# A change to a kernel

A Trainium2 kernel in raw Bass. Each change is traced through the code before it is run; then its result is given, and at the end why.

## The inputs

From the reference program:

~~~python
D_MODEL = 1024
BATCH = 1
SEQ = 1024
DEPTH = 2
DEC_BATCH = 1
DEC_SEQ = 64
PAST_LEN = 512
CHUNK = 64
WIDTH_A = 512
WIDTH_B = 512
MIX_WIDTH = WIDTH_A + WIDTH_B
SSM_GROUP_CH = 16
SSM_GROUPS = WIDTH_A // SSM_GROUP_CH
SSM_STATE = 64
POOL_WINDOWS = (2, 4, 8, 16)
POOL_GROUPS = len(POOL_WINDOWS)
POOL_GROUP_CH = WIDTH_B // POOL_GROUPS
POOL_HIST = max(POOL_WINDOWS) - 1
D_FF = 4 * D_MODEL
RMS_EPS = 1e-5
DT_MIN = 1e-3
DT_MAX = 1e-1
kernel_name = "s5_pool_hybrid_stream_step"
_drawn_inputs = setup_inputs
def setup_inputs(seed: int = 0) -> dict:
    key = jax.random.key(seed)
    ks = jax.random.split(key, 24)
    f32 = jnp.float32
    nrm = lambda k, s, sc: jax.random.normal(k, s, f32) * sc
    n_idx = jnp.arange(SSM_STATE, dtype=f32)
    lam_re = -0.5 + 0.01 * jax.random.normal(ks[5], (DEPTH, SSM_GROUPS, SSM_STATE), f32)
    lam_im = math.pi * n_idx[None, None, :] + 0.01 * jax.random.normal(ks[6], (DEPTH, SSM_GROUPS, SSM_STATE), f32)
    log_dt = jax.random.uniform(ks[7], (DEPTH, SSM_GROUPS), f32, math.log(DT_MIN), math.log(DT_MAX))
    return {
        "x_prompt": nrm(ks[0], (BATCH, SEQ, D_MODEL), 1.0),
        "x_sample": nrm(ks[1], (DEC_BATCH, DEC_SEQ, D_MODEL), 1.0),
        "state_ssm_re": nrm(ks[2], (DEPTH, DEC_BATCH, SSM_GROUPS, SSM_STATE), 0.1),
        "state_ssm_im": nrm(ks[3], (DEPTH, DEC_BATCH, SSM_GROUPS, SSM_STATE), 0.1),
        "state_pool": nrm(ks[4], (DEPTH, DEC_BATCH, POOL_HIST, WIDTH_B), 1.0),
        "g_mix": 1.0 + nrm(ks[8], (DEPTH, D_MODEL), 0.02),
        "g_ffn": 1.0 + nrm(ks[9], (DEPTH, D_MODEL), 0.02),
        "w_in": nrm(ks[10], (DEPTH, D_MODEL, MIX_WIDTH), D_MODEL ** -0.5),
        "ssm_lambda_re": lam_re,
        "ssm_lambda_im": lam_im,
        "ssm_log_dt": log_dt,
        "ssm_b_re": nrm(ks[11], (DEPTH, SSM_GROUPS, SSM_STATE, SSM_GROUP_CH), (2 * SSM_GROUP_CH) ** -0.5),
        "ssm_b_im": nrm(ks[12], (DEPTH, SSM_GROUPS, SSM_STATE, SSM_GROUP_CH), (2 * SSM_GROUP_CH) ** -0.5),
        "ssm_c_re": nrm(ks[13], (DEPTH, SSM_GROUPS, SSM_GROUP_CH, SSM_STATE), (2 * SSM_STATE) ** -0.5),
        "ssm_c_im": nrm(ks[14], (DEPTH, SSM_GROUPS, SSM_GROUP_CH, SSM_STATE), (2 * SSM_STATE) ** -0.5),
        "ssm_d": nrm(ks[15], (DEPTH, WIDTH_A), 1.0),
        "w_glu": nrm(ks[16], (DEPTH, WIDTH_A, WIDTH_A), WIDTH_A ** -0.5),
        "w_pool": nrm(ks[17], (DEPTH, POOL_GROUPS, POOL_GROUP_CH, POOL_GROUP_CH), POOL_GROUP_CH ** -0.5),
        "pool_scale": 1.0 + nrm(ks[18], (DEPTH, WIDTH_B), 0.05),
        "w_out": nrm(ks[19], (DEPTH, MIX_WIDTH, D_MODEL), MIX_WIDTH ** -0.5),
        "w_ff1": nrm(ks[20], (DEPTH, D_MODEL, D_FF), D_MODEL ** -0.5),
        "w_ff2": nrm(ks[21], (DEPTH, D_FF, D_MODEL), D_FF ** -0.5),
        "g_final": 1.0 + nrm(ks[22], (D_MODEL,), 0.02),
    }
def setup_inputs(seed=0):
    import zlib
    import numpy as np
    out = dict(_drawn_inputs(seed))
    spreads = {}
    factors = {'ssm_lambda_re': 3.14, 'ssm_c_re': 3.127, 'ssm_c_im': 3.169, 'g_final': 2.815}
    for name, (base, spread) in spreads.items():
        noise = np.random.default_rng([zlib.crc32(name.encode()), seed]).standard_normal(out[name].shape)
        drawn = base * np.exp(spread * noise) if base else spread * noise
        out[name] = __import__('jax').numpy.asarray(drawn.astype(out[name].dtype))
    for name, factor in factors.items():
        out[name] = (out[name] * factor).astype(out[name].dtype)
    return out
~~~

## The kernel

This version passes the check below. Parts that the changes do not touch are left out, as marked.

~~~python
from contextlib import ExitStack
import numpy as np
import concourse.bass as bass
from concourse import mybir
F32 = mybir.dt.float32
F32R = mybir.dt.float32r
ALU = mybir.AluOpType
ACT = mybir.ActivationFunctionType
P = 128
DM = 1024
LAYERS = 2
SEQ, DSEQ = 1024, 64
BLK = 8
JP, JS = SEQ // BLK, DSEQ // BLK
J = JP + JS
JW = J + 1
T = BLK * J
KD = DM // P
KA = 4
DFF = 4 * DM
GROUPS, CH, ST = 32, 16, 64
GP = GROUPS // 2
EPS = 1e-5
CHUNKS = ((0, 3), (3, 6), (6, 8))
WIDE = 3 * J
B_WIN, B_WOB, B_GLU, B_WOA, B_FF = 0, 8, 12, 14, 18
# ... lines 27 to 31 left out
NM = 17
C_LRE, C_LIM, C_LDT = 0, 16, 32
C_M = 48
C_BRE = C_M + NM * GP
# ... lines 36 to 48 left out
def small_numbers():
    order = []
    def sums(phase):
        order.extend(("sum", phase, c) for c in range(3))
    def turns(l, q):
        order.extend(("turn", l, q, ri) for ri in range(2))
    def kernels(l, q):
# ... lines 56 to 61 stand in the diff
        if t < 6:
            turns(0, t - 2)
        if t in KERNEL_AFTER:
            kernels(0, KERNEL_AFTER[t])
    sums(1)
# ... lines 67 to 75 left out
def hybrid_trunk(nc, x_in, w_blocks, w_pool, prep_in, gain0, layer_in, dstate_in,
# ... lines 77 to 84 left out
    SM = small_numbers()
    with ExitStack() as ctx:
        base = ((nc.sbuf_base + 31) // 32) * 32
        words = (nc.sbuf_usable_end - base) // 4
        def at(name, offset, shape, dt=F32):
            assert offset + int(np.prod(shape[1:])) <= words, name
            return nc.alloc_sbuf_tensor_at(name, list(shape), dt, offset=base + 4 * offset)
        def sem(name):
            return ctx.enter_context(nc.semaphore(name))
# ... lines 94 to 103 left out
        H = KD * T
# ... lines 105 to 108 left out
        cy = at("carry_weights", 2 * H, [P, GP, 2, P])
        kin = at("intra_weights", 2 * H + 4096, [P, GROUPS, P])
        G = 3 * H
        ghi = at("hidden_high", G, [P, KA, T], F32R)
        glo = at("hidden_low", G + 4352, [P, KA, T], F32R)
        ublk = at("u_blocks", G, [P, GROUPS, J])
# ... lines 115 to 125 left out
        class Prep:
            def __init__(self, l):
# ... lines 128 to 132 left out
                self.pp = here("prep_in", [P, C_HIST])
                self.pwr = here("power_re", [P, NM, GP])
                self.pwi = here("power_im", [P, NM, GP])
                self.bbr = here("bbar_re", [P, GP, CH])
                self.bbi = here("bbar_im", [P, GP, CH])
                self.nci = here("minus_c_im", [P, GP, CH])
                self.phase = here("phasor", [P, 2, GP])
# ... lines 140 to 146 stand in the diff
                    self.kst = at("k_stage_0", A + 2176, [CH, 2, 4, P])
                    self.rot = rot
                    assert o + 1152 <= E + 8448
                else:
                    z = o
                    self.rot = at("rotations_1", o, [P, 2, 2, GP // 2, J])
                    self.rot_tmp = at("rot_products_1", o + 4352, [P, 2, 512])
# ... lines 154 to 167 left out
        A = R + 6144
        rms = at("rms", A, [P, T])
        late = at("dve_products_late", A, [P, 4, 4 * J])
        tr = at("work_r", A + 1088, [P, T])
        ts = at("work_s", A + 2176, [P, T])
        S = A + 3264
        ones = at("ones", S, [P, P])
# ... lines 175 to 177 left out
        eps_col = at("epsilon", S + 176, [P, 1])
        dd = at("d_and_init", S + 184, [P, ND])
        prep_of = [Prep(l) for l in range(LAYERS)]
        ps = [ctx.enter_context(nc.psum_tensor(f"tile{i}", [P, 3, 512], F32)) for i in range(2)]
        sm = [ctx.enter_context(nc.psum_tensor(f"small{i}", [P, 512], F32)) for i in range(2)]
# ... lines 183 to 187 left out
        small_done = sem("small_done")
        small_free = sem("small_free")
        carry_done = sem("carry_done")
        carry_free = sem("carry_free")
# ... lines 192 to 199 stand in the diff
        x_kept = sem("x_kept_s")
        rstd = sem("rstd")
        ones_set = sem("ones_set")
        dve = sem("dve_step")
        pp_in = sem("pp_in")
# ... lines 205 to 213 left out
        y_quart = sem("y_quart")
# ... lines 215 to 220 left out
        cy_out = sem("cy_out")
# ... lines 222 to 234 left out
        st_v = sem("st_v")
# ... lines 236 to 265 left out
            return l * NT + T_FF + 12 * cc + m
        def ff2_tile(l, cc, m):
# ... lines 268 to 274 stand in the diff
            def fetch(b):
                l, n = divmod(b, NB)
                if b > 1:
                    sp.wait_ge(wlo_made, b - 1)
                cc, n = divmod(n - B_FF, 8)
                if cc < 0 or n < KA:
                    src = w_blocks[b if cc < 0 else l * NB + B_FF + 16 * (cc // 2) + KA * (cc % 2) + n]
                    sp.dma_start(raw[:, b % 2, :], src).then_inc(raw_landed[b % 2], 16)
# ... lines 283 to 288 left out
            def store_u(l, q):
                sp.wait_ge(tile_free, l * NT + q + 1 + 2)
                sp.dma_start(ua_dram[q * P:(q + 1) * P].rearrange("a t j -> a (t j)"),
                             (tr, ts)[q % 2][:, :]).then_inc(ua_out, 16)
            def turn_u(l, q):
                sp.wait_ge(ua_out, 16 * (KA * l + q + 1))
                for tau in range(BLK):
                    sp.dma_start(ublk[CH * tau:CH * tau + CH, 8 * q:8 * q + 8, :],
                                 ua_dram[q * P:(q + 1) * P, tau, :].rearrange("(g c) j -> c g j", c=CH)
# ... lines 298 to 308 stand in the diff
                for b in range(2, B_FF + 2):
                    if 4 <= b < 8:
                        store_u(l, b - 4)
                    fetch(LB + b)
                    if b == 3:
                        sp.wait_ge(h_made, l * 16 + 8)
                        sp.dma_start(lp[:, :], layer_in[l]).then_inc(lp_in, 16)
                        sp.dma_start(ph[:, :], prep_in[l, :, C_HIST:NPP]).then_inc(ph_in, 16)
                        if l:
                            sp.wait_ge(x_kept, 16 * KD)
                        sp.dma_start(wp[:, :, :].rearrange("p k d -> p (k d)"), w_pool[l]).then_inc(wp_in, 16)
                    if 4 <= b < 8:
                        turn_u(l, b - 4)
                    if b == B_GLU + 1:
                        for q in range(4):
                            sp.wait_ge(ya_out[q], 16 * BLK * (l + 1))
                            sp.dma_start(ya[:, q, :], ya_dram[q * P:(q + 1) * P].rearrange("a t j -> a (t j)")
                                         ).then_inc(ya_in[q], 16)
                for b in range(B_FF + 2, NB + 2):
                    if LB + b < LAYERS * NB:
                        fetch(LB + b)
                    if l == 0 and b == B_FF + 2:
# ... lines 331 to 337 stand in the diff
                        sp.wait_ge(k_out, 256)
                        sp.dma_start(rot[:, :, :, :, :].rearrange("p h i g j -> p (h i g j)"), rot_dram).then_inc(rot_in, 16)
                        sp.dma_start(bt_all[:, :, :, :], bt_dram).then_inc(bt_in, 16)
        @block.tensor
        def _(pe):
            def products(tile, slot, col, k, xh, xl, first, last):
                for n, (wt, xt) in enumerate(((whi, xh), (whi, xl), (wlo, xh))):
                    lhs = wt[:, slot, col * P:(col + 1) * P]
                    for c, (a, b) in enumerate(CHUNKS):
                        mm = pe.matmul(ps[tile][:, c, 0:(b - a) * J], lhs, xt[:, k, a * J:b * J],
                                       start=(first and n == 0), stop=(last and n == 2))
                return mm
            def product(tile, slot, col0, n_k, xh, xl, ready=None, backwards=False):
                order = list(range(n_k))[::-1] if backwards else list(range(n_k))
                for k in order:
                    if ready:
                        ready(k)
                    mm = products(tile, slot, col0 + k, k, xh, xl, k == order[0], k == order[-1])
                mm.then_inc(tile_done, 1)
# ... lines 357 to 360 left out
            def small_at(n):
                pe.wait_ge(small_free, n + 1)
                return sm[n % 2]
# ... lines 364 to 378 stand in the diff
                for ri in range(2):
                    out = small_at(SM["turn", l, q, ri])
                    for g in range(4):
                        mm = pe.transpose(out[:, g * P:(g + 1) * P],
                                          d.xq[:, ri, g, :, :].rearrange("p t c -> p (t c)"),
                                          d.pp[:, C_ID:C_ID + P])
                    mm.then_inc(small_done, 1)
# ... lines 386 to 400 stand in the diff
                    pe.wait_ge(small_free, SM["turn", 0, q, 1] + 1 + 2)
                elif q == 0:
                    pe.wait_ge(bt_in, 16)
                for g in range(4):
# ... lines 405 to 412 stand in the diff
                    mm.then_inc(small_done, 1)
            pe.wait_ge(ones_set, 1)
            for l in range(LAYERS):
                LB, LT = l * NB, l * NT
                for t in range(KD):
                    tile_at(LT + t)
                    block_at(LB + t)
# ... lines 420 to 435 stand in the diff
                            drives(0, t - 3)
                        if 2 <= t < 6:
# ... lines 438 to 440 left out
                    elif 2 <= t < 6:
                        drives(1, t - 2)
                pe.wait_ge(wp_in, 16 * (l + 1))
                for i in range(KA):
# ... lines 445 to 447 left out
                    for c, (a, b) in enumerate(CHUNKS):
                        out = ps[i % 2][:, c, 0:(b - a) * J].rearrange("p (t j) -> p t j", j=J)
                        pe.matmul(out[:, :, 0:JP], wp[:, k, :], ub[:, k, a:b, 2:2 + JP], start=True, stop=True)
                        mm = pe.matmul(out[:, :, JP:J], wp[:, k, :], ub[:, k, a:b, JP + 4:J + 4],
                                       start=True, stop=True)
                    mm.then_inc(tile_done, 1)
# ... lines 454 to 458 left out
                def wob(n):
                    half_tile(B_WOB, T_WOB, n, ybh, ybl, None if n else
                              lambda k: pe.wait_ge(tile_free, LT + T_POOL + KA - k + 2), True)
                def carry(q):
                    if q == 0:
                        pe.wait_ge(small_free, SM["drive", l, GP - 1] + 1 + 2)
                        if l == 0:
                            pe.wait_ge(small_free, SM["kernel", 0, 3, 1] + 1 + 2)
# ... lines 467 to 499 stand in the diff
                    carry(2)
                    wob(4)
                    carry(3)
                    for n in range(5, 8):
                        wob(n)
# ... lines 505 to 508 left out
                pe.wait_ge(carry_free, l * GP + GP)
# ... lines 510 to 546 left out
        def _(act):
            act.sem_inc(small_free, 2)
# ... lines 549 to 555 left out
            def finish(m, phase, gain, keep):
                if m > 2:
                    act.wait_ge(sq_added, 7 * (phase - 1) + m - 2)
                dst = (tr, ts)[m % 2] if m else rms
                act.activation(dst[:, :], x[:, m, :], ACT.Square).then_inc(sq_made, 1)
                if gain is not None:
                    act.activation(hhi[:, m, :], x[:, m, :], ACT.Copy, scale=gain[:, m:m + 1]).then_inc(hhi_made, 1)
# ... lines 563 to 574 stand in the diff
                    act.activation(rms[:, a * J:b * J], sm[n % 2][:, 0:(b - a) * J], ACT.Sqrt,
                                   scale=1.0 / DM, bias=eps_col[:, :]).then_inc(small_free, 1)
            def turns(l, q):
                d = prep_of[l]
                if l == 0 and q:
                    act.wait_ge(small_done, SM["drive", 0, 4 * q - 1] + 1)
# ... lines 581 to 585 left out
                for ri in range(2):
                    n = SM["turn", l, q, ri]
                    act.wait_ge(small_done, n + 1)
                    act.activation(d.bt[:, :, ri, :], sm[n % 2][:, :].rearrange("p (g n) -> p g n", n=P),
                                   ACT.Copy).then_inc(small_free, 1)
            def kernels(l, q):
# ... lines 592 to 596 left out
                for gl in range(2):
                    n = SM["kernel", l, q, gl]
                    act.wait_ge(small_done, n + 1)
                    act.activation(d.kst[:, gl, :, :], sm[n % 2][0:CH, :].rearrange("p (g n) -> p g n", n=P),
                                   ACT.Copy).then_inc(small_free, 1)
            def drives(l, q):
                for g in range(4 * q, 4 * q + 4):
                    n = SM["drive", l, g]
                    act.wait_ge(small_done, n + 1)
                    act.activation(w[:, g, :, 0:J], sm[n % 2][:, 0:2 * J].rearrange("p (r j) -> p r j", j=J),
                                   ACT.Copy).then_inc(small_free, 1)
            def exponents(l):
                d = prep_of[l]
                act.wait_ge(pp_in, 16 * (l + 1))
                act.activation(d.q[:, 0, :], d.pp[:, C_LDT:C_LDT + GP], ACT.Exp).then_inc(prep_a, 1)
            def sines(l):
# ... lines 613 to 616 left out
                act.activation(d.k[:, :, :], d.r[:, :, :], ACT.Sin, scale=0.5).then_inc(prep_a, 1)
# ... lines 618 to 622 left out
            for m in range(KD):
                act.wait_ge(x_in_s[m], 16)
                act.activation(hhi[:, m, :], x[:, m, :], ACT.Copy, scale=g0[:, m:m + 1]).then_inc(hhi_made, 1)
# ... lines 626 to 633 stand in the diff
                LB, LT = l * NB, l * NT
                for t in range(KD):
# ... lines 636 to 657 left out
                def wob_ahead(i):
                    ahead(LB + B_WOB + i + 2, LT + T_WOB + 2 * i + 1)
                def carried(q):
                    for u in range(4 * q, 4 * q + 4):
                        act.wait_ge(carry_done, l * GP + u + 1)
                        g = 2 * (u - u % 2) + u % 2
                        act.activation(ublk[:, g:g + 3:2, :], sm[u % 2][:, 0:2 * J].rearrange("p (n j) -> p n j", j=J),
                                       ACT.Copy).then_inc(carry_free, 1)
                    act.wait_ge(carry_free, l * GP + 4 * q + 4)
                    for tau in range(BLK):
                        act.dma_start(ya_dram[q * P:(q + 1) * P, tau, :].rearrange("(g c) j -> c g j", c=CH),
                                      ublk[CH * tau:CH * tau + CH, 8 * q:8 * q + 8, :]).then_inc(ya_out[q], 16)
# ... lines 670 to 697 stand in the diff
                    for pt_, out in halves(ps[m % 2], (tr, ts)[m % 2][:, :]):
                        ins = act.activation(out, pt_, ACT.Sigmoid)
# ... lines 700 to 710 left out
                for cc in range(NC):
                    for m in range(KA):
                        n = ff1_tile(l, cc, m)
                        act.wait_ge(tile_free, n + 1 + 2)
                        act.activation(ghi[:, m, :], tr[:, :], ACT.Square).then_inc(ghi_made, 1)
# ... lines 716 to 743 left out
        def _(v):
# ... lines 745 to 755 left out
                                    ALU.subtract).then_inc(wlo_made, 1)
            def low_h(m, n, gain):
# ... lines 758 to 769 stand in the diff
                return ap.unsqueeze(1).broadcast_to([P, n, GP])
            def angles(l):
                d = prep_of[l]
                lre, lim = d.pp[:, C_LRE:C_LRE + GP], d.pp[:, C_LIM:C_LIM + GP]
                ms = d.pp[:, C_M:C_M + NM * GP].rearrange("p (m g) -> p m g", g=GP)
# ... lines 775 to 793 left out
            def discretised(l):
# ... lines 795 to 827 left out
                t0, t1 = (a[:, :, :].rearrange("p m g -> p (m g)")[:, 0:256].rearrange("p (g c) -> p g c", c=CH)
                          for a in (d.th, d.k))
                tt(d.bbr[:, :, :], qr, br, ALU.mult)
                tt(t0, qi, bi, ALU.mult)
                tt(d.bbi[:, :, :], qr, bi, ALU.mult)
                tt(t1, qi, br, ALU.mult)
                step.wait()
                tt(d.bbr[:, :, :], d.bbr[:, :, :], t0, ALU.subtract)
                tt(d.bbi[:, :, :], d.bbi[:, :, :], t1, ALU.add)
                v.tensor_scalar(d.nci[:, :, :], d.pp[:, C_CIM:C_CIM + 256].rearrange("p (g c) -> p g c", c=CH),
# ... lines 838 to 849 stand in the diff
                    step.wait()
                    tt(t0, a, fr, ALU.mult)
# ... lines 852 to 858 stand in the diff
                    for i in range(2):
                        step(v.tensor_copy(d.rot[:, :, i, :, 0:1],
                                           d.phase[:, i, :].rearrange("p (h g) -> p h g", h=2).unsqueeze(3)))
                    for n in (1, 2, 4, 8):
                        for h in range(2):
                            doubled(l, n, h)
                elif piece == 1:
                    for n in (16, 32):
                        for h in range(2):
# ... lines 868 to 874 stand in the diff
                        if i:
                            ins.then_inc(rot_made, 1)
                        else:
                            step(ins)
            def drive_weights(l, q):
                d = prep_of[l]
                if q:
                    v.wait_ge(small_done, SM["turn", l, q - 1, 1] + 1)
                if l and q == 0:
                    v.wait_ge(rot_out, 16)
                pr, pi = (t[:, 0:BLK, 4 * q:4 * q + 4].rearrange("p m g -> p g m").unsqueeze(3)
                          .broadcast_to([P, 4, BLK, CH]) for t in (d.pwr, d.pwi))
                br, bi = (t[:, 4 * q:4 * q + 4, :].unsqueeze(2).broadcast_to([P, 4, BLK, CH]) for t in (d.bbr, d.bbi))
                t0, t1 = (d.pt[:, i, 0:512].rearrange("p (g m c) -> p g m c", m=BLK, c=CH) for i in range(2))
                step.wait()
                tt(t0, pr, br, ALU.mult)
                tt(t1, pi, bi, ALU.mult)
                step.wait()
                tt(d.xq[:, 0, :, :, :], t0, t1, ALU.subtract)
                step.wait()
                tt(t0, pr, bi, ALU.mult)
                tt(t1, pi, br, ALU.mult)
                step.wait()
                v.tensor_tensor(d.xq[:, 1, :, :, :], t0, t1, ALU.add).then_inc(x_quart, 1)
                v.wait_ge(x_quart, l * 4 + q + 1)
            def carry_weights(l, q):
                d = prep_of[l]
                if q:
                    v.wait_ge(small_done, SM["kernel", l, q - 1, 1] + 1)
                    v.wait_ge(cy_out, 32 * (l * 4 + q))
                cr = d.pp[:, C_CRE:C_CRE + 256].rearrange("p (g c) -> p g c", c=CH)
                ci = d.pp[:, C_CIM:C_CIM + 256].rearrange("p (g c) -> p g c", c=CH)
                pr, pi = (t[:, BLK:2 * BLK + 1, 4 * q:4 * q + 4].rearrange("p m g -> p g m").unsqueeze(3)
                          .broadcast_to([P, 4, BLK + 1, CH]) for t in (d.pwr, d.pwi))
                t0, t1 = (d.pt[:, i, :].rearrange("p (g m c) -> p g m c", m=BLK + 1, c=CH) for i in range(2))
                ab = [[t[:, 4 * q:4 * q + 4, :].unsqueeze(2).broadcast_to([P, 4, BLK + 1, CH]) for t in pair]
                      for pair in ((cr, ci), (d.nci, cr))]
                step.wait()
                tt(t0, pr, ab[0][0], ALU.mult)
                tt(t1, pi, ab[0][1], ALU.mult)
                step.wait()
                tt(d.yq[:, 0, :, :, :], t0, t1, ALU.subtract)
                step.wait()
                tt(t0, pr, ab[1][0], ALU.mult)
                tt(t1, pi, ab[1][1], ALU.mult)
                step.wait()
                v.tensor_tensor(d.yq[:, 1, :, :, :], t0, t1, ALU.subtract).then_inc(y_quart, 1)
                v.wait_ge(y_quart, l * 4 + q + 1)
            def fix_kernel(l, q):
# ... lines 924 to 932 left out
                v.wait_ge(small_free, SM["kernel", l, q, 1] + 1 + 2)
# ... lines 934 to 973 left out
            def pre(l, q, tmp=scratch):
                v.wait_ge(small_free, SM["drive", l, 4 * q + 3] + 1 + 2)
                if l and q == 0:
                    v.wait_ge(rot_in, 16)
                if l == 0 and q % 2 == 0:
                    v.wait_ge(rot_made, q // 2 + 1)
                turned(q, -1, 0, tmp)
            def scan(l, q):
                if q == 0:
                    v.wait_ge(dd_in, 16 * (l + 1))
                step.wait()
                for g in range(4 * q, 4 * q + 4):
                    for ri in range(2):
                        step(v.tensor_tensor_scan(w[:, g, ri, 0:JP], rmag[:, g:g + 1].to_broadcast([P, JP]),
                                                  w[:, g, ri, 0:JP], 0.0, ALU.mult, ALU.add))
                        step(v.tensor_tensor_scan(w[:, g, ri, JP:J], rmag[:, g:g + 1].to_broadcast([P, JS]),
                                                  w[:, g, ri, JP:J], dd[:, D_INIT + ri * GP + g:D_INIT + ri * GP + g + 1],
                                                  ALU.mult, ALU.add))
            def post(l, q, tmp=late):
                turned(q, 1, 1, tmp)
                step.wait()
                g = slice(4 * q, 4 * q + 4)
                for s, j in enumerate((JP, J)):
                    step(v.tensor_copy(fin[:, s, :, g], w[:, g, :, j].rearrange("p g r -> p r g")))
                step.wait()
                step(v.memset(w[:, g, :, 0:1], 0.0))
                v.tensor_copy(w[:, g, :, JP],
                              dd[:, D_INIT:D_INIT + 2 * GP].rearrange("p (r g) -> p g r", r=2)[:, g, :]).then_inc(st_v, 1)
                v.wait_ge(st_v, l * 4 + q + 1)
                step.wait()
            v.memset(eps_col[:, :], EPS)
            v.memset(ones[:, :], 1.0).then_inc(ones_set, 1)
            v.memset(zero[:, :], 0.0).then_inc(zero_set, 1)
            angles(0)
            split_lo(0)
            v.wait_ge(const_in, 16)
# ... lines 1010 to 1020 stand in the diff
                    v.wait_ge(tile_done, LT + t + 1)
                    if t >= 2:
                        v.wait_ge(ua_out, 16 * (KA * l + t - 1))
                    for pt_, out, r in halves(ps[t % 2], (tr, ts)[t % 2][:, :], (rms[:, :],)):
# ... lines 1025 to 1027 left out
                def win_b(t):
                    k = KD - 1 - t
                    v.wait_ge(tile_done, LT + t + 1)
                    if l == 0 and t == KD - 1:
                        v.wait_ge(small_done, SM["turn", 0, 3, 1] + 1)
# ... lines 1033 to 1057 left out
                def add_to_x(n, m):
                    v.wait_ge(tile_done, n + 1)
                    for pt_, xt in halves(ps[n % 2], x[:, m, :]):
                        ins = v.tensor_tensor(xt, pt_, xt, ALU.add)
                    ins.then_inc(tile_free, 1)
                def wob(m):
                    v.wait_ge(x_back[m], 16 * (l + 1))
                    add_to_x(LT + T_WOB + m, m)
                    if m % 2 and m < 7:
                        split_lo(LB + B_WOB + m // 2 + 2)
# ... lines 1068 to 1076 stand in the diff
                    carry_weights(0, 0)
                    win_a(3)
                    drive_weights(0, 2)
# ... lines 1080 to 1087 stand in the diff
                    fix_kernel(0, 1)
                    pooled(0, 3)
                    win_b(6)
                    carry_weights(0, 3)
# ... lines 1092 to 1095 left out
                    fix_kernel(0, 3)
                    pooled(0, 0)
# ... lines 1098 to 1118 stand in the diff
                    win_a(0)
                    win_a(1)
                    win_a(2)
                    pre(1, 0)
                    scan(1, 0)
                    post(1, 0, scratch)
# ... lines 1125 to 1153 left out
                for m in range(KA):
                    v.wait_ge(sig_made, l * KA + m + 1)
                    v.tensor_tensor(ya[:, m, :], ya[:, m, :], (tr, ts)[m % 2][:, :], ALU.mult).then_inc(tile_free, 1)
# ... lines 1157 to 1166 left out
                for cc in range(NC):
                    for m in range(KA):
# ... lines 1169 to 1174 left out
                        v.tensor_tensor(ts[:, :], tr[:, :], tr[:, :], ALU.mult).then_inc(sq_v, 1)
                        split_lo(ff_block(l, cc, m) + 2)
                        h = (l * NC + cc) * KA + m + 1
                        v.wait_ge(sq_v, h)
# ... lines 1179 to 1195 stand in the diff
                        if m % 2:
                            split_lo(ff_block(l, cc, KA + m // 2) + 2)
                        if l == 0 and m == 6 and cc in PREP_CHUNKS:
                            fix_kernel(1, PREP_CHUNKS[cc])
# ... lines 1200 to 1206 left out
        def _(pool):
            def add_squares(phase):
                for m in range(1, KD):
                    pool.wait_ge(sq_made, 8 * phase + m + 1)
                    if m > 1:
                        pool.wait_ge(sq_added, 7 * (phase - 1) + m - 1)
                    pool.tensor_tensor(rms[:, :], rms[:, :], (tr, ts)[m % 2][:, :], ALU.add).then_inc(sq_added, 1)
# ... lines 1214 to 1217 left out
            def drive_weights_out(q):
                pool.wait_ge(small_free, SM["turn", 1, q, 1] + 1 + 2)
                pool.dma_start(bt_dram[:, 4 * q:4 * q + 4, :, :], prep_of[1].bt[:, :, :, :]).then_inc(bt_out, 16)
# ... lines 1221 to 1226 left out
            def kernels_out(l, q):
                pool.wait_ge(k_fixed, l * 4 + q + 1)
                for gl in range(2):
                    pool.dma_start(k_dram[l, :, 8 * q + gl:8 * q + 8:2, 112:240],
                                   prep_of[l].kst[:, gl, :, :]).then_inc(k_out, 16)
# ... lines 1232 to 1234 left out
            def carry_in(l):
                pool.wait_ge(tile_done, l * NT + KD)
                pool.wait_ge(cy_out, 128 * (l + 1))
                pool.dma_start(cy[:, :, :, :], cy_dram[l]).then_inc(cy_in, 16)
# ... lines 1239 to 1289 left out
def kernel(**inputs):
# ... lines 1291 to 1340 left out
    outs = {"y_t": (KD, P, T), "pool_t": (LAYERS, P, 128), "ssm_t": (LAYERS, P, 64)}
# ... lines 1342 to 1352 left out
~~~

## The check

Each version is built for the chip and then run in the instruction-level simulator with its race detector on. The run must end, and the outputs must be finite and agree with the reference within bounds. A version can fail by a data race, a semaphore race, a deadlock, NaN or inf, wrong values, a read of memory that it has not written, or a refusal by the build. The simulator fills memory that was never written with NaN and refuses most reads of bytes that still belong to an earlier tile.

## Change 1, to the kernel above

~~~diff
--- before.py
+++ after.py
@@ -56,6 +56,7 @@
         order.extend(("kernel", l, q, gl) for gl in range(2))
     def drives(l, q):
         order.extend(("drive", l, 4 * q + g) for g in range(4))
+    sums(0)
     for t in range(2, 8):
         if 3 <= t < 7:
             drives(0, t - 3)
@@ -140,7 +141,7 @@
                 self.diag = here("d_diagonal", [CH, 8, CH][:1] + [8 * CH])
                 if l == 0:
                     z = E
-                    self.rot_tmp = at("rot_products_0", o, [P, 2, 512])
+                    self.rot_tmp = at("rot_products_0", 4480, [P, 2, 512])
                     self.yq = at("y_quarter_0", o, [P, 2, 4, BLK + 1, CH])
                     self.xq, self.bt = xq0, stage0
                     self.pt = at("prep_products_0", 4480, [P, 2, 576])
@@ -192,8 +193,7 @@
         const_in = sem("const_in")
         x_in_s = [sem(f"x_in{i}") for i in range(KD)]
         sq_made = sem("sq_made")
-        sq_summed = sem("sq_summed")
-        roots_made = sem("roots_made")
+        first_added = sem("first_added")
         sq_added = sem("sq_added")
         hhi_made = sem("hhi_made")
         h_made = sem("h_made")
@@ -268,7 +268,7 @@
             return l * NT + T_FF + 12 * cc + KA + m
         def ff_block(l, cc, n):
             return l * NB + B_FF + 8 * cc + n
-        PREP_CHUNKS = {cc: cc - 1 for cc in range(1, 5)}
+        PREP_CHUNKS = {cc: cc - 2 for cc in range(2, 6)}
         block = ctx.enter_context(nc.Block())
         @block.sync
         def _(sp):
@@ -298,11 +298,14 @@
                                  ).then_inc(ublk_in[q], 16)
             def load_prep(l):
                 sp.dma_start(prep_of[l].pp[:, 0:C_BRE], prep_in[l, :, 0:C_BRE]).then_inc(pp_in, 16)
+                load_more(l)
+            def load_more(l):
                 sp.dma_start(prep_of[l].pp[:, C_BRE:], prep_in[l, :, C_BRE:C_HIST]).then_inc(bc_in, 16)
                 sp.dma_start(dd[:, :], dstate_in[l]).then_inc(dd_in, 16)
             sp.dma_start(g0[:, :], gain0).then_inc(const_in, 16)
-            load_prep(0)
+            sp.dma_start(prep_of[0].pp[:, 0:C_BRE], prep_in[0, :, 0:C_BRE]).then_inc(pp_in, 16)
             fetch(0)
+            load_more(0)
             fetch(1)
             for l in range(LAYERS):
                 LB, LT = l * NB, l * NT
@@ -331,7 +334,7 @@
                         sp.wait_ge(zlo_made, KA)
                         sp.wait_ge(st_v, 4)
                         load_prep(1)
-                    if l == 0 and b == B_FF + 8 * 6:
+                    if l == 0 and b == B_FF + 8 * 6 + 3:
                         sp.wait_ge(rot_out, 16)
                         sp.wait_ge(bt_out, 64)
                         sp.wait_ge(cy_out, 256)
@@ -364,15 +367,12 @@
             def sum_part(phase, c):
                 a, b = CHUNKS[c]
                 out = small_at(SM["sum", phase, c])
-                pe.wait_ge(sq_added, 7 * phase)
+                if phase:
+                    pe.wait_ge(sq_added, 7 * phase)
+                else:
+                    pe.wait_ge(first_added, KD - 1)
                 pe.matmul(out[:, 0:(b - a) * J], ones[:, :], rms[:, a * J:b * J],
                           start=True, stop=True).then_inc(small_done, 1)
-            def summed(m):
-                pe.wait_ge(sq_made, m + 1)
-                for c, (a, b) in enumerate(CHUNKS):
-                    mm = pe.matmul(ps[1][:, c, 0:(b - a) * J], ones[:, :], (rms, tr, ts)[m % 3][:, a * J:b * J],
-                                   start=(m == 0), stop=(m == KD - 1))
-                mm.then_inc(sq_summed, 1)
             def turns(l, q):
                 d = prep_of[l]
                 pe.wait_ge(x_quart, l * 4 + q + 1)
@@ -386,15 +386,16 @@
             def kernels(l, q):
                 d = prep_of[l]
                 pe.wait_ge(y_quart, l * 4 + q + 1)
-                for gl in range(2):
-                    out = small_at(SM["kernel", l, q, gl])
-                    rows = slice(ST * gl, ST * gl + ST)
-                    for g in range(4):
-                        for ri, b in enumerate((d.bbr, d.bbi)):
-                            mm = pe.matmul(out[0:CH, g * P:(g + 1) * P], b[rows, 4 * q + g, :],
+                outs = [small_at(SM["kernel", l, q, gl]) for gl in range(2)]
+                for g in range(4):
+                    for ri, b in enumerate((d.bbr, d.bbi)):
+                        for gl in range(2):
+                            rows = slice(ST * gl, ST * gl + ST)
+                            mm = pe.matmul(outs[gl][0:CH, g * P:(g + 1) * P], b[rows, 4 * q + g, :],
                                            d.yq[rows, ri, g, 0:BLK, :].rearrange("p t c -> p (t c)"),
                                            start=(ri == 0), stop=(ri == 1))
-                    mm.then_inc(small_done, 1)
+                            if g == 3 and ri == 1:
+                                mm.then_inc(small_done, 1)
             def drives(l, q):
                 pe.wait_ge(ublk_in[q], 16 * BLK * (l + 1))
                 if l == 0:
@@ -405,8 +406,8 @@
                     n = SM["drive", l, 4 * q + g]
                     out = small_at(n)
                     bt = stage0[:, g] if l == 0 else bt_all[:, 4 * q + g]
-                    for gl in range(2):
-                        for ri in range(2):
+                    for ri in range(2):
+                        for gl in range(2):
                             mm = pe.matmul(out[ST * gl:ST * gl + ST, ri * J:(ri + 1) * J],
                                            bt[:, ri, ST * gl:ST * gl + ST],
                                            ublk[:, 2 * (4 * q + g) + gl, :], start=True, stop=True)
@@ -420,16 +421,11 @@
                     def ready(k):
                         if t == 0:
                             pe.wait_ge(h_made, l * 16 + k + 1)
-                        if l and t == 1 and k == 1:
-                            sum_part(2, 0)
-                            sum_part(2, 1)
-                        if l and t == 1 and k == 4:
-                            sum_part(2, 2)
-                        if l == 0 and t == 0 and k:
-                            summed(k - 1)
-                    if l == 0 and t == 1:
-                        summed(KD - 1)
-                        pe.wait_ge(roots_made, 3)
+                        if t == 1 and k == 1:
+                            sum_part(2 * l, 0)
+                            sum_part(2 * l, 1)
+                        if t == 1 and k == 4:
+                            sum_part(2 * l, 2)
                     product(t % 2, t % 2, 0, KD, hhi, hlo, ready)
                     if l == 0:
                         if 3 <= t < 7:
@@ -467,33 +463,38 @@
                         pe.wait_ge(kin_in, 16 * BLK * (l + 1))
                         pe.wait_ge(cy_in, 16 * (l + 1))
                     pe.wait_ge(st_v, l * 4 + q + 1)
-                    for u in range(4 * q, 4 * q + 4):
-                        if u >= 2:
-                            pe.wait_ge(carry_free, l * GP + u - 1)
-                        gl = u % 2
-                        rows = slice(ST * gl, ST * gl + ST)
+                    for u in range(4 * q, 4 * q + 4, 2):
+                        for gl in range(2):
+                            if u:
+                                pe.wait_ge(carry_free, l * GP + u + gl - 1)
+                            for i in range(2):
+                                pe.matmul(sm[gl][:, i * J:(i + 1) * J], kin[:, 2 * (u + i) + gl, :],
+                                          ublk[:, 2 * (u + i) + gl, :], start=(i == 0), stop=False)
                         for i in range(2):
-                            g = u - gl + i
-                            out = sm[gl][:, i * J:(i + 1) * J]
-                            pe.matmul(out, kin[:, 2 * g + gl, :], ublk[:, 2 * g + gl, :], start=True, stop=False)
-                            pe.matmul(out, cy[rows, g, 0, :], w[rows, g, 0, 0:J], start=False, stop=False)
-                            mm = pe.matmul(out, cy[rows, g, 1, :], w[rows, g, 1, 0:J], start=False, stop=True)
-                        mm.then_inc(carry_done, 1)
+                            for ri in range(2):
+                                for gl in range(2):
+                                    rows = slice(ST * gl, ST * gl + ST)
+                                    mm = pe.matmul(sm[gl][:, i * J:(i + 1) * J], cy[rows, u + i, ri, :],
+                                                   w[rows, u + i, ri, 0:J], start=False, stop=(i == 1 and ri == 1))
+                                    if i == 1 and ri == 1:
+                                        mm.then_inc(carry_done, 1)
                 if l == 0:
-                    for n in range(4):
-                        wob(n)
+                    wob(0)
+                    wob(1)
+                    wob(2)
                     carry(0)
+                    wob(3)
+                    wob(4)
                     carry(1)
-                    wob(4)
+                    wob(5)
                     carry(2)
-                    wob(5)
                     carry(3)
                     wob(6)
                     wob(7)
                 else:
                     wob(0)
+                    wob(1)
                     carry(0)
-                    wob(1)
                     carry(1)
                     wob(2)
                     wob(3)
@@ -563,12 +564,6 @@
                 if keep is not None:
                     act.dma_start(keep, x[:, m, :]).then_inc(x_kept, 16)
             def roots(phase):
-                if phase == 0:
-                    act.wait_ge(sq_summed, KD)
-                    for c, (a, b) in enumerate(CHUNKS):
-                        act.activation(rms[:, a * J:b * J], ps[1][:, c, 0:(b - a) * J], ACT.Sqrt,
-                                       scale=1.0 / DM, bias=eps_col[:, :]).then_inc(roots_made, 1)
-                    return
                 for c, (a, b) in enumerate(CHUNKS):
                     n = SM["sum", phase, c]
                     act.wait_ge(small_done, n + 1)
@@ -626,8 +621,8 @@
                 if m == 0:
                     sines(0)
                 if m > 2:
-                    act.wait_ge(sq_summed, m - 2)
-                act.activation((rms, tr, ts)[m % 3][:, :], x[:, m, :], ACT.Square).then_inc(sq_made, 1)
+                    act.wait_ge(first_added, m - 2)
+                act.activation(((tr, ts)[m % 2] if m else rms)[:, :], x[:, m, :], ACT.Square).then_inc(sq_made, 1)
             split_hi(1)
             act.wait_ge(ones_set, 1)
             for l in range(LAYERS):
@@ -670,28 +665,35 @@
                 def gelus(q):
                     act.wait_ge(ya_in[q], 16 * (l + 1))
                     act.activation(ya[:, q, :], ya[:, q, :], ACT.Gelu_apprx_tanh).then_inc(gelu_made, 1)
+                def z(q):
                     act.wait_ge(gelu_made, l * KA + q + 1)
-                    if q == 0:
-                        act.wait_ge(st_v, l * 4 + 4)
                     act.activation(zhi[:, q, :], ya[:, q, :], ACT.Copy).then_inc(z_made, 1)
                 if l == 0:
                     wob_ahead(0)
+                    carried(0)
                     wob_ahead(1)
+                    carried(1)
+                    gelus(0)
+                    wob_ahead(2)
+                    carried(2)
+                    carried(3)
+                else:
+                    wob_ahead(0)
                     carried(0)
                     carried(1)
-                    carried(2)
-                    wob_ahead(2)
-                    carried(3)
-                else:
-                    carried(0)
-                    wob_ahead(0)
-                    carried(1)
                     wob_ahead(1)
+                    gelus(0)
                     carried(2)
                     carried(3)
                     wob_ahead(2)
-                for q in range(4):
-                    gelus(q)
+                act.wait_ge(st_v, l * 4 + 4)
+                gelus(1)
+                z(0)
+                gelus(2)
+                z(1)
+                gelus(3)
+                z(2)
+                z(3)
                 wob_ahead(3)
                 for m in range(KA):
                     act.wait_ge(tile_done, LT + T_GLU + m + 1)
@@ -758,12 +760,14 @@
                 v.wait_ge(hhi_made, n + 1)
                 v.scalar_tensor_tensor(hlo[:, m, :], x[:, m, :], gain[:, m:m + 1], f32(hhi[:, m, :]),
                                        ALU.mult, ALU.subtract).then_inc(h_made, 1)
+            def add_first(m):
+                v.wait_ge(sq_made, m + 1)
+                if m > 1:
+                    v.wait_ge(first_added, m - 1)
+                v.tensor_tensor(rms[:, :], rms[:, :], (tr, ts)[m % 2][:, :], ALU.add).then_inc(first_added, 1)
             def inverse(phase):
                 for c, (a, b) in enumerate(CHUNKS):
-                    if phase:
-                        v.wait_ge(small_free, SM["sum", phase, c] + 1 + 2)
-                    else:
-                        v.wait_ge(roots_made, c + 1)
+                    v.wait_ge(small_free, SM["sum", phase, c] + 1 + 2)
                     v.reciprocal(rms[:, a * J:b * J], rms[:, a * J:b * J]).then_inc(rstd, 1)
                 v.wait_ge(rstd, 3 * phase + 3)
             def over(ap, n):
@@ -838,12 +842,12 @@
                                 -1.0, None, ALU.mult).then_inc(tables_made, 1)
                 step.wait()
                 v.wait_ge(tables_made, l + 1)
-            def doubled(l, n, h):
+            def doubled(l, n, h, tmp=None):
                 d = prep_of[l]
                 r = d.rot[:, h]
                 nh = 2 if h == slice(0, 2) else 1
                 r = d.rot if nh == 2 else d.rot[:, h:h + 1]
-                t0, t1 = (d.rot_tmp[:, i, 0:nh * 8 * n].rearrange("p (h g j) -> p h g j", h=nh, j=n) for i in range(2))
+                t0, t1 = ((d.rot_tmp if tmp is None else tmp)[:, i, 0:nh * 8 * n].rearrange("p (h g j) -> p h g j", h=nh, j=n) for i in range(2))
                 fr, fi = (r[:, :, i, :, n - 1:n].broadcast_to([P, nh, 8, n]) for i in range(2))
                 sr, si = (r[:, :, i, :, 0:n] for i in range(2))
                 for ri, (a, b, op) in enumerate(((sr, si, ALU.subtract), (si, sr, ALU.add))):
@@ -852,7 +856,7 @@
                     tt(t1, b, fi, ALU.mult)
                     step.wait()
                     tt(r[:, :, ri, :, n:2 * n], t0, t1, op)
-            def rotations(l, piece):
+            def rotations(l, piece, tmp=None):
                 d = prep_of[l]
                 if piece == 0:
                     step.wait()
@@ -868,7 +872,7 @@
                             doubled(l, n, h)
                 else:
                     h = piece - 2
-                    doubled(l, 64, h)
+                    doubled(l, 64, h, tmp)
                     step.wait()
                     for i in range(2):
                         ins = v.tensor_copy(d.rot[:, h, i, :, JP:J], d.rot[:, h, i, :, 0:JS])
@@ -1010,11 +1014,11 @@
             for m in range(KD):
                 v.wait_ge(x_in_s[m], 16)
                 low_h(m, m, g0)
-                if m == 3:
-                    discretised(0)
+                if m > 1:
+                    add_first(m - 1)
+            add_first(KD - 1)
             split_lo(1)
-            rotations(0, 0)
-            rotations(0, 1)
+            discretised(0)
             for l in range(LAYERS):
                 LB, LT = l * NB, l * NT
                 def win_a(t):
@@ -1068,9 +1072,9 @@
                 if l == 0:
                     inverse(0)
                     win_a(0)
-                    rotations(0, 2)
+                    rotations(0, 0)
                     win_a(1)
-                    rotations(0, 3)
+                    rotations(0, 1)
                     drive_weights(0, 0)
                     win_a(2)
                     drive_weights(0, 1)
@@ -1080,8 +1084,7 @@
                     carry_weights(0, 1)
                     fix_kernel(0, 0)
                     win_b(4)
-                    pre(0, 0)
-                    scan(0, 0)
+                    rotations(0, 2)
                     drive_weights(0, 3)
                     win_b(5)
                     carry_weights(0, 2)
@@ -1098,21 +1101,26 @@
                     v.wait_ge(lp_in, 16)
                     for i in range(KA):
                         y_b(i)
+                    pre(0, 0, late)
+                    scan(0, 0)
+                    wob(0)
+                    post(0, 0)
+                    wob(1)
                     pre(0, 1, late)
                     scan(0, 1)
-                    post(0, 0)
+                    wob(2)
                     post(0, 1)
-                    wob(0)
+                    rotations(0, 3, late)
+                    wob(3)
                     pre(0, 2, late)
+                    wob(4)
                     scan(0, 2)
-                    wob(1)
                     post(0, 2)
-                    wob(2)
+                    wob(5)
                     pre(0, 3, late)
                     scan(0, 3)
-                    wob(3)
                     post(0, 3)
-                    for m in range(4, KD):
+                    for m in range(6, KD):
                         wob(m)
                 else:
                     inverse(2)
@@ -1179,17 +1187,15 @@
                         v.wait_ge(ghi_made, h)
                         v.tensor_tensor(glo[:, m, :], ts[:, :], f32(ghi[:, m, :]), ALU.subtract).then_inc(hid_made, 1)
                         if l == 0:
-                            if cc == 0:
-                                (angles, discretised, lambda l: rotations(l, 0), lambda l: rotations(l, 1))[m](1)
+                            if cc == 0 and m < 3:
+                                (angles, discretised, lambda l: rotations(l, 0))[m](1)
+                            elif cc == 1 and m < 3:
+                                rotations(1, 1 + m)
                             elif cc in PREP_CHUNKS:
-                                q = PREP_CHUNKS[cc]
-                                if m == 0 and q == 0:
-                                    rotations(1, 2)
-                                    rotations(1, 3)
                                 if m == 1:
-                                    drive_weights(1, q)
-                                if m == 3:
-                                    carry_weights(1, q)
+                                    drive_weights(1, PREP_CHUNKS[cc])
+                                if m == 2:
+                                    carry_weights(1, PREP_CHUNKS[cc])
                     for m in range(KD):
                         n = ff2_tile(l, cc, m)
                         add_to_x(n, m)
~~~

### Trace

1. Hunks, in order.
 - `sums(0)` heads the small-bank order, shifting layer 0 indices by 3.
 - `rot_products_0` moves from `o` to 4480, over `prep_products_0`.
 - `sq_summed` and `roots_made` go; `first_added` comes.
 - `PREP_CHUNKS` becomes {2:0, 3:1, 4:2, 5:3}.
 - The sync queue splits `load_prep(0)` around `fetch(0)`; the layer 1 reload moves to `b == B_FF + 51`.
 - PE: `summed` is removed and `sum_part` serves phase 0; `kernels`, `drives` and `carry` interleave row or column halves; `wob`/`carry` order changes.
 - ACT: `roots(0)` uses the small banks; first squares use `rms`, `ts`, `tr`; `gelus` splits from `z`.
 - DVE: `add_first`; `discretised`, `rotations`, `pre`, `scan`, `post`, `wob` and the layer 1 prep move.

2. First squares. ACT writes m=0 to `rms`, 1 to `ts`, 2 to `tr`, 3 to `ts`. At m=3 it waits `first_added >= 1`, so add 1 has read `ts`; at m=7 it waits for 5, so add 5 has read `ts`. `add_first(m)` waits `sq_made >= m+1` and, for m>1, `first_added >= m-1`, which covers the DVE read-after-write on `rms`.

3. Can these block each other? DVE at m=2 does `low_h(2)`, then add 1, needing 2 squares. ACT's m=3 `hhi` precedes its wait, so `low_h(3)` proceeds; add 2 needs 3 squares, already issued. At the end, add 7 needs `sq_made` 8, and ACT's m=7 square needs 5 adds, given after `low_h(6)`. The chain moves. `split_lo(1)` follows add 7, and `split_hi(1)` follows square 7.

4. Phase 0 sums. PE at t=1, k=1 waits `first_added >= 7`, writes small 0 and 1; at k=4 small 2 waits `small_free >= 3`, meaning one root. Could ACT reach `roots(0)` only after tile 1? Its call site is left out. The old code had PE wait `roots_made >= 3` before tile 1, so `roots(0)` already stood ahead of any ACT wait on tile 1. `inverse(0)` waits `small_free` 3, 4, 5, which ACT's Sqrt raises. Each root overwrites only its own chunk of `rms`, after the matmul that read it.

5. Parity shift. The printed users take `sm[n % 2]` from `SM`, so both ends shift together. `carry` uses `sm[gl]` and waits `small_free` past the last drive and kernel; ACT reads `sm[u % 2]`.

6. `kernels`: the outputs have consecutive n, hence different banks. The second `small_at` needs only item n-1 freed, not the first kernel item. Row halves 0–63 and 64–127 go to different banks, so the row-tile bank rule in the Trainium skill's PSUM page is kept. Within a bank each g is start, then accumulate, before the next g starts. `drives`: every matmul has `start=True` on its own 64 partitions; nothing accumulates.

7. `carry`, u=0. The i=0 kin matmul starts and clears the written bits of the bank; i=1 with `start=False` finds them clear on columns J..2J and overwrites. The cy matmuls then add to both halves with no second clear. This is the first-matmul-only idiom that PSUM page gives for disjoint columns. 2J = 272 fits 512. The last `stop` alone is set at i=1; the page says that flag has no effect.

8. `carry` indices and waits. Old u=2 had g=2,3 with gl=0; new u=2, gl=0 has g=u+i=2,3. Old u=3 matches gl=1. Waits: u=2 gives `carry_free` 1 and 2, u=14 gives 13 and 14, as in the old u-1. `carry_done` rises for gl=0, then gl=1, in PE order. ACT's overwrite of even `ublk` groups follows all kin reads of those groups.

9. `rot_tmp` at 4480 shares bytes with `pt`; both are DVE only. `doubled` and `drive_weights` each begin with `step.wait()`. `rotations(0,0)` runs after `win_a(0)`, past all first-phase x reads: `inverse(0)` follows every square and `low_h`. Leaving `o` protects `yq` when `rotations(0,2)` falls between `carry_weights(0,1)` and `(0,2)`. The map of the first H words is left out.

10. `rotations(0,3, late)` uses `late[:, i, 0:512]`; a row is 4·136 = 544. It follows `post(0,1)`, which ends in `step.wait()`. `pre(0,0)` and `pre(0,1)` need `rot_made` 1 from `rotations(0,2)`; `pre(0,2)` needs 2, given just before. `pre(0,0, late)` takes the same point where `pre(0,1, late)` first used those bytes.

11. Layer 0 wob cycle. PE runs wob 0, 1, 2, carry 0, wob 3, 4, carry 1, wob 5, carry 2, 3, wob 6, 7. wob(2) needs DVE `wob(0)`, before `post(0,0)`. carry 0 needs `st_v` 1, after it. wob(3) needs DVE `wob(1)`; carry 1 needs `post(0,1)`, preceded by DVE `wob(2)`; carry 2 needs `post(0,2)`, preceded by `wob(4)`; carry 3 follows DVE `wob(5)`. Each PE tile precedes the carry that depends on it.

12. Does early `gelus(0)` block ACT? It needs `ya_in[0]`, sent after the sync queue's `fetch(13)`, which waits `wlo_made >= 12`, blocks 0 to 11. Block 11 is split low in DVE `wob(3)` and high in `wob_ahead(1)`, which precedes `gelus(0)`. PE wob(3) precedes carry 1. In layer 1, PE reaches wob(3) after carry 1, and ACT has done `carried(1)` and `wob_ahead(1)` first. No printed cycle. DVE's layer 1 tail and the `x_back` loads are left out; an `x_back` load gated on `st_v` would matter for the earlier `wob(0)`, but no printed line shows that.

13. `z(0)` keeps `st_v >= 4`, now waited before `gelus(1)`, and still follows `carried(3)`. Each `z(q)` waits its own `gelu_made` count.

14. Layer 1 prep. Rotations 1, 2, 3 fall at chunk 1, m = 0, 1, 2; `drive_weights(1,0)` in chunk 2 waits `rot_out`. The last `fix_kernel(1,3)` is at chunk 5, m=6. The reload at b=69 follows `fetch(69)`, needing `wlo_made` 68, i.e. block 67, split at chunk 5, m=7, after that fix. So DVE has already issued what `k_out >= 256` needs, and the four output waits guard the reused bytes.

15. Weighing. No fault appears in the printed lines. The riskiest access is the new `carry` accumulation, closed by `start=(i == 0)`; the riskiest order is `gelus(0)` before `carried(2)`, closed by `wob_ahead(1)` preceding it. Remaining doubt sits in unseen `x_back` waits and memory map. The forecast is a pass.

Verdict before the run: it passes the check (chance of passing: 77 in 100).

### Result

The version passed the check. It also gave the right result on a Trainium2 chip.

## Why change 1 passed

A near version failed with a data race:

~~~text
RaceCondition: Single-core race (core 0)
WRITE(rot_products_0_99) without proper synchronization with prior op READ(y_quarter_0_100) that updates cy_out to 48, but this WRITE only waited on cy_out >= 32. The prior op is SDMA packets on SWDGE queue 0 (qPoolDynamic) engines 0,1,2,3,4,5,6,7,8,9,10,11,12,13,14,15 (#6 on engine 0).
Prior Instruction I-17716 :  PL DMACopy wait:S[y_quart]>=2 out=[dt.float32@cy_dram_set+1024:[[4096, 128], [256, 4], [1, 128]]] in=[dt.float32@y_quarter_0_100_set+16:[[1152, 128], [144, 4], [1, 128]]] queue=qPoolDynamic mode=Copy oob_is_err=True cce_op=AluOpType.bypass single_packet=False ant_dge_precooked=False  update:S[cy_out]+=16
[cut]
~~~

From that version to this one:

~~~diff
--- before.py
+++ after.py
@@ -142,5 +142,5 @@
                 if l == 0:
                     z = E
-                    self.rot_tmp = at("rot_products_0", o, [P, 2, 512])
+                    self.rot_tmp = at("rot_products_0", 4480, [P, 2, 512])
                     self.yq = at("y_quarter_0", o, [P, 2, 4, BLK + 1, CH])
                     self.xq, self.bt = xq0, stage0
@@ -675,7 +675,7 @@
                     carried(1)
                     gelus(0)
+                    wob_ahead(2)
                     carried(2)
                     carried(3)
-                    wob_ahead(2)
                 else:
                     wob_ahead(0)
@@ -843,10 +843,10 @@
                 step.wait()
                 v.wait_ge(tables_made, l + 1)
-            def doubled(l, n, h):
+            def doubled(l, n, h, tmp=None):
                 d = prep_of[l]
                 r = d.rot[:, h]
                 nh = 2 if h == slice(0, 2) else 1
                 r = d.rot if nh == 2 else d.rot[:, h:h + 1]
-                t0, t1 = (d.rot_tmp[:, i, 0:nh * 8 * n].rearrange("p (h g j) -> p h g j", h=nh, j=n) for i in range(2))
+                t0, t1 = ((d.rot_tmp if tmp is None else tmp)[:, i, 0:nh * 8 * n].rearrange("p (h g j) -> p h g j", h=nh, j=n) for i in range(2))
                 fr, fi = (r[:, :, i, :, n - 1:n].broadcast_to([P, nh, 8, n]) for i in range(2))
                 sr, si = (r[:, :, i, :, 0:n] for i in range(2))
@@ -857,5 +857,5 @@
                     step.wait()
                     tt(r[:, :, ri, :, n:2 * n], t0, t1, op)
-            def rotations(l, piece):
+            def rotations(l, piece, tmp=None):
                 d = prep_of[l]
                 if piece == 0:
@@ -873,5 +873,5 @@
                 else:
                     h = piece - 2
-                    doubled(l, 64, h)
+                    doubled(l, 64, h, tmp)
                     step.wait()
                     for i in range(2):
@@ -1111,5 +1111,5 @@
                     wob(2)
                     post(0, 1)
-                    rotations(0, 3)
+                    rotations(0, 3, late)
                     wob(3)
                     pre(0, 2, late)
~~~

The easiest place to break was the scratch for `rotations(0, 2)`. It now runs after `carry_weights(0, 1)`, while Pool DMAs may still read `y_quarter_0`. In the near version `rot_products_0` sat at `o`, as `y_quarter_0` does. The message names that pair: a write to `rot_products_0_99` against a read of `y_quarter_0_100`. The read waits `y_quart` >= 2 (quarter 1) and raises `cy_out` to 48; the write had waited only for 32. `carry_weights(0, 1)` waits for 32 and `carry_weights(0, 2)` for 64, so the write is the one in `rotations(0, 2)`, the only call between them that writes that scratch.

This version puts the scratch at 4480, over `prep_products_0`. Every printed user of that buffer is on the vector engine, and `doubled` and `drive_weights` wait on `step` before overwriting it. `rotations(0, 3, late)` takes its scratch from `late`, past `post(0, 1)`, which is declared at `A` and not at `o`.

The kernel before the change could share `o` because `rotations(0, 2)` and `rotations(0, 3)` ended before `carry_weights(0, 0)` wrote `yq`.

The deciding rule is the message's and the code's: a compute engine's write over bytes that a DMA reads must be ordered after that DMA's completion, and here the `cy_out` count waited for did not cover it.

The trace in hindsight. The forecast was right. Step 9 decided it: "Leaving `o` protects `yq` when `rotations(0,2)` falls between `carry_weights(0,1)` and `(0,2)`" is the pair in the near version's message. Step 15 nevertheless ranked the `carry` accumulation as the riskiest access. The recounts hold: `cy_out` 32 and 64 around `rotations(0,2)`, 512 of 544 words in step 10, block 67 in step 14. Steps 4, 9 and 12 touched left-out lines (the call of `roots(0)`, the map of the first words, the `x_back` loads). The simulator pass settles these for the simulator; the chip run shows a right result there.

To carry over. When a DVE step is moved later in a schedule, list every buffer placed at the same offset as its scratch, and check that the semaphore count already waited for covers the last DMA reading that buffer.
